# A change to a kernel

A Trainium2 kernel in raw Bass. Each change is traced through the code before it is run; then its result is given, and at the end why.

## The inputs

From the reference program:

~~~python
D_MODEL = 1024
BATCH = 1
SEQ = 1024
DEPTH = 1
MIX_WIDTH = D_MODEL
ATT_WIDTH = MIX_WIDTH // 2
RWKV_WIDTH = MIX_WIDTH - ATT_WIDTH
HD_ATT = 64
H_ATT = ATT_WIDTH // HD_ATT
HD_RWKV = 64
H_RWKV = RWKV_WIDTH // HD_RWKV
Q_LORA = 256
KV_LATENT = 128
IDX_HEADS = 8
IDX_DIM = 64
TOPK_MAX = 256
Q_BLOCK = 128
NUM_BUCKETS = 32
MAX_DISTANCE = 128
DECAY_LORA = 64
AAA_LORA = 64
GATE_LORA = 160
GN_EPS = 64e-5
ATT_COLS = Q_LORA + KV_LATENT + IDX_DIM + IDX_HEADS
RWKV_COLS = 3 * RWKV_WIDTH + DECAY_LORA + AAA_LORA + GATE_LORA
IN_COLS = ATT_COLS + RWKV_COLS
D_FF = -(-8 * D_MODEL // 768) * 256
NORM_EPS = 1e-6
CHUNK = 64
CONV_DIM = D_MODEL // 2
CONV_WIDTH = 3
N_HEADS = 8
NOPE_DIM = 64
ROPE_DIM = 32
V_DIM = 64
Q_LORA_2 = 384
KV_LORA = 256
ROPE_THETA = 10000.0
D_FF_2 = 2816
PLE_DIM = 256
EPS = 1e-6
QK_DIM = NOPE_DIM + ROPE_DIM
SPLIT_SIZES = (CONV_DIM, CONV_DIM, CONV_DIM, Q_LORA_2, KV_LORA, ROPE_DIM, D_MODEL, D_MODEL)
_drawn_inputs = setup_inputs
def setup_inputs(seed=0):
    out = dict(first_inputs(seed))
    for name, value in second_inputs(seed + 1).items():
        if name != "x":
            out[name + "_2"] = value
    return out
def setup_inputs(seed=0):
    import zlib
    import numpy as np
    out = dict(_drawn_inputs(seed))
    spreads = {}
    factors = {'ffn_post_norm': 2.845,
     'q_norm': 4.461,
     'kv_norm': 3.725,
     'idx_k_norm': 5.228,
     'w_decay_up': 8.0,
     'a0': 2.678,
     'k_k': 8.0,
     'ln_x_gain': 3.24,
     'ln_x_bias': 7.032,
     'g_q_lat_2': 8.0,
     'g_kv_lat_2': 8.0,
     'b_ffn_conv_2': 7.71}
    for name, (base, spread) in spreads.items():
        noise = np.random.default_rng([zlib.crc32(name.encode()), seed]).standard_normal(out[name].shape)
        drawn = base * np.exp(spread * noise) if base else spread * noise
        out[name] = __import__('jax').numpy.asarray(drawn.astype(out[name].dtype))
    for name, factor in factors.items():
        out[name] = (out[name] * factor).astype(out[name].dtype)
    return out
~~~

## The kernel

This version passes the check below. Parts that the changes do not touch are left out, as marked.

~~~python
import concourse.bass as bass
from concourse import mybir
import numpy as np
F = mybir.dt.float32
BF = mybir.dt.bfloat16
I32 = mybir.dt.int32
FR = mybir.dt.float32r
ALU = mybir.AluOpType
ACT = mybir.ActivationFunctionType
AX = mybir.AxisListType.X
MUL, ADD, SUB, MAX, POW = ALU.mult, ALU.add, ALU.subtract, ALU.max, ALU.pow
T, D, NT = 1024, 1024, 8
# ... lines 13 to 18 left out
SLOT = 2048
# ... lines 20 to 45 left out
    offs, at = {}, 0
# ... lines 47 to 61 left out
    def up(self, event=None, by=1):
        self.n += by
        if event is not None:
            self.marks[event] = self.n
        return self.sem, by
    def mark(self, event):
        self.marks[event] = self.n
    def at(self, event):
        return self.sem, max(self.marks.get(event, 1), 1) if self.counting else self.marks[event]
    def own(self):
        return self.sem, max(self.n, 1)
    counting = True
class Blank:
    def wait_ge(self, *a, **k):
        return self
# ... lines 77 to 81 left out
        self.nc, self.base, self.at, self.end = nc, base, a, b
# ... lines 83 to 102 left out
        before = self.held.get(i)
# ... lines 104 to 109 left out
    def free(self, b):
        signal, event = self.until_[b]
        return signal.at(event)
    def until(self, b, signal, event):
        self.until_[b] = (signal, event)
# ... lines 115 to 122 left out
NSLOT = 5
# ... lines 124 to 158 left out
def layout(nc, I, out):
    K = Plan()
    K.nc, K.I, K.out = nc, I, out
    table, hot, corner, offs = constants()
    K.offs = offs
    base = -(-nc.sbuf_base // 32) * 32
    TOTAL = 53200
    K.W1 = W1 = TOTAL
    K.W0 = W0 = NSLOT * SLOT + 2664
    K.M0 = M0 = W0 + 8192
    K.HI0 = HI0 = W0 + 16384
    K.region = region = lambda a, b: Region(nc, base, a, b)
    K.psum = nc.alloc_psum_tensor("psum", [128, 4096], F).ap()
    K.T, K.V, K.S, K.G = Signal(nc, "tensor_done"), Signal(nc, "vector_done"), Signal(nc, "scalar_done"), Signal(nc, "pool_done")
    K.D = {}
# ... lines 174 to 179 left out
    K.slots = [region(i * SLOT, (i + 1) * SLOT).take("slot", SLOT) for i in range(NSLOT)]
    K.raws = [region(i * 1024, (i + 1) * 1024).take("raw", 1024) for i in range(4)]
# ... lines 182 to 184 left out
    K.wpairs = [pair(HI0 + 8192 + i * 2048, "wcut", 1024) for i in range(3)]
    K.xpairs = [pair(HI0 + (22528, 14336, 15360, 16384)[i], "xcut", 512) for i in range(4)]
    gl = region(NSLOT * SLOT, W0)
    K.ident, K.cols, K.CF, K.nhalf, K.cst = [gl.take(n, w) for n, w in (
        ("ident", 128), ("cols", 112), ("CF", 176), ("nhalf", 64), ("cst", 16))]
    K.AB = gl.take("AB", 6, 8)
    K.st = gl.take("st", 64)
    K.GB, K.GB2 = gl.take("GB", 1024), gl.take("GBB", 1024)
    K.m8 = gl.take("m8", 8)
    K.C, at = {}, 0
    for n, w in VECTORS:
        K.C[n] = at
        at += w // 128
    K.table = lambda n: I["c_table"][:, offs[n][0]:offs[n][0] + offs[n][1]]
    K.x1d = nc.dram_tensor("x_one", [1024, 1024], F).ap()
    K.x2d = nc.dram_tensor("x_two", [1024, 1024], F).ap()
    K.pd = nc.dram_tensor("p_rows", [1025, 1536], F).ap()
    K.vbd = nc.dram_tensor("bias_rows", [8, 128, 1152], F)
    K.lat_d = nc.dram_tensor("latents", [128, 4096], F).ap()
    scr = region(W1 - 3488, W1)
    K.rows, K.rowsF = scr.take("rows", 128), scr.take("rowsF", 2, 128)
    K.cs, K.csz, K.th, K.sel = scr.take("cs", 8), scr.take("csz", 8, 32), scr.take("th", 8), scr.take("sel", 128)
    K.mrow = [scr.take("mrow", 256) for _ in range(2)]
    K.modc, K.nrow, K.relb = scr.take("modc", 48), scr.take("nrow", 2, 1024), scr.take("relb", 8)
    K.hT = region(W0, M0).take("hT", 8, 1024)
    r = region(M0, HI0)
    K.xt, K.sq = [r.take("xt", 1024) for _ in range(NT)], region(HI0, HI0 + 1024).take("sq", 1024)
    K.mixT = region(M0, HI0).take("mixT", 8, 1024)
    K.spill = region(M0, M0 + 4096).take("spill", 4096)
    def latents(a):
        return (a[:, 0:2048].rearrange("p (q n) -> p q n", q=2), a[:, 2048:3072].rearrange("p (q n) -> p q n", q=8), a[:, 3072:4096])
    K.cqT, K.ckv, K.ckvT = latents(K.spill)
    K.iqT = region(M0 + 4096, HI0).take("iqT", 4, 1024)
    r = region(HI0, W1 - 3488)
    K.scores, K.lora = r.take("scores", 4224), r.take("lora", 3, 1024)
    K.P3 = r.at
    K.stage = [r.take("stage", 8, 256) for _ in range(2)]
    K.rl = [r.take("rl", 1024) for _ in range(2)]
    K.ikT, K.att, K.iw = r.take("ikT", 1024), r.take("att", 8, 456), r.take("iw", 8, 8)
    K.kvB, K.ikB, K.zrow = r.take("kvB", 128), r.take("ikB", 64), r.take("zrow", 12)
    K.oh = r.take("oh", 1152)
    r = region(M0 + 4096, HI0)
    K.counts = [r.take("counted", 512, dt=BF) for _ in range(3)]
    K.over, K.tied, K.rank = r.take("over", 512, dt=BF), r.take("tied", 512, dt=BF), r.take("rank", 1024)
    K.maskb = region(HI0, HI0 + 2112).take("maskb", 2112, dt=BF)
    K.top = region(W1 - 48, W1).take("top", 8, 6)
    K.sqs3 = [region(a, a + 4 * n).take("squares", 4, n) for a, n in ((K.P3, 256), (K.P3 + 1024, 128), (K.P3 + 1536, 64))]
    K.lprev, K.ikk = K.rl[0], K.rl[1].rearrange("p (t n) -> p t n", t=8)
    lo, ph, spare, mlow = region(W0, M0), region(K.P3, W1 - 48), region(0, NSLOT * SLOT), region(M0, M0 + 4096)
# ... lines 234 to 238 left out
    K.MK, K.XX, K.TX, K.RR = five(lo, "MK", 2), five(lo, "XX", 2), heads(lo, "TX", 2), five(lo, "RR", 3)
    K.T1, later = heads(ph, "T1", 2), [ph.take("Pe", 512) for _ in range(2)]
    assert ph.at == K.P3 + 2048
    K.tmy, K.rowG, K.muV = ph.take("tmy", 512), ph.take("rowG", 2, 512), ph.take("muV", 512)
    assert ph.at == K.P3 + 4096
    K.wlo, K.wg0, K.wg1, K.mk = ph.take("wlo", 512), ph.take("wg", 512), ph.take("wg", 512), ph.take("mk", MASKS)
    K.muB, K.rowB, K.mx, K.prev = ph.take("muB", 1024), ph.take("rowB", 5, 512), ph.take("mx", 1024), ph.take("prev", 1024)
    K.sig, K.aa, K.Pi, K.kk, K.Pm, K.tmp = [ph.take(n, 512) for n in ("sig", "aa", "Pi", "kk", "Pm", "tmp")]
    K.Pes = [ph.take("Pe", 512)] + later
    K.PCs, K.sm, K.bon, K.H = ph.take("PC", 4, 8), ph.take("sm", 6, 8), ph.take("bon", 5, 8), ph.take("state", 4, 64)
    K.LV, K.rT = heads(spare, "LV", 2), [spare.take("rT", 4, 128) for _ in range(2)]
    assert spare.at == SLOT
    K.aT, K.bT, K.kT = [spare.take(n, 4, 128) for n in ("aT", "bT", "kT")]
    K.rT = [spare.take("rT", 4, 128)] + K.rT
    K.UT, K.Z = heads(spare, "UT", 2), heads(spare, "Z", 2)
    assert spare.at == 3 * SLOT
    K.SA = spare.take("SA", 2, 4, 64)
    K.Y, K.ysq, K.prevV = spare.take("Y", 512), spare.take("ysq", 512), spare.take("prevV", 512)
    K.gt = K.ysq
    K.vb, K.bt, K.kn = [[(mlow if i < (3, 3, 2)[k] else spare).take(n, 512) for i in range(4)] for k, n in enumerate(("vrow", "brow", "krow"))]
    mb = offs["cum"][0]
    K.mask = lambda n: K.mk[:, offs[n][0] - mb:offs[n][0] - mb + offs[n][1]]
    K.id64 = K.mask("id64")
    K.mk_src = I["c_table"][:, mb:mb + MASKS]
    r = region(W0, M0)
    K.back = r.take("spill", 4096)
    K.cqT2, K.ckv2, K.ckvT2 = latents(K.back)
    K.wuk, K.wuv = r.take("wuk", 8, 64), r.take("wuv", 8, 64)
    r, mid, last = region(HI0 + 4224, W1), region(2 * SLOT, 4 * SLOT), region(4 * SLOT, 5 * SLOT)
    K.qT1 = [r.take("qTa", 1024) for _ in range(2)]
    K.kT1 = [r.take("kTa", 1024)]
    assert r.at == K.P3
    K.Mh = [r.take("Mh", 1024) for _ in range(2)]
    K.Lg = [r.take("Lg", 1024) for _ in range(2)]
    K.idbf, K.s1 = r.take("idbf", 64, dt=BF), r.take("sa", 4, 8)
# ... lines 274 to 291 left out
    lo, r = region(W0, M0), region(H0, W1)
# ... lines 293 to 324 left out
def bank(K, b, n=1):
    return K.psum[:, b * 512:(b + n) * 512]
# ... lines 327 to 419 left out
def proj_tensor(pe, K):
# ... lines 421 to 428 left out
    for t in range(NT):
# ... lines 430 to 433 left out
        for k in range(8):
            o = bank(K, b + k // 4)[:, k % 4 * 128:k % 4 * 128 + 128]
            tr = pe.transpose(o, K.xt[t][:, k * 128:(k + 1) * 128], K.ident)
# ... lines 437 to 573 left out
def proj_vector(v, K):
# ... lines 575 to 638 left out
    for i in range(len(ROW_STEPS) + 1):
        if i == 4:
            for m in (1, 2):
                L = K.lora[0:(128, 128, 32)[m], m, :]
# ... lines 643 to 824 left out
def proj_scalar(s, K):
# ... lines 826 to 846 left out
    for k in SCALED_BY_ACT:
        s.activation(K.hT[:, k, :], K.hT[:, k, :], ACT.Identity, scale=K.AB[:, 0, k:k + 1],
                     bias=K.AB[:, 1, k:k + 1]).then_inc(*S.up(("hT", k)))
# ... lines 850 to 876 left out
    s.dma_start(K.vbd.ap(), K.oh[0:8, :].unsqueeze(1).to_broadcast([8, 128, 1152])).then_inc(*D["bias"].up("bias", 16))
# ... lines 878 to 887 left out
def lora_scalar(s, K, m):
    M, b = LORA[m][2:]
    s.wait_ge(*K.T.at(("lora", m)))
    s.activation(K.lora[0:M, m, :], bank(K, b, 2)[0:M, :], ACT.Copy).then_inc(*K.S.up(("lora", m)))
def low_scalar(s, K, m):
    L = K.lora[0:(64, 128, 32)[m], m, :]
    s.wait_ge(*K.V.at(("shift", m)))
    s.activation(L, L, ACT.Tanh, scale=0.5 if m else 1.0).then_inc(*K.S.up(("gate tanh", m)))
def lat_scalar(s, K, step, b):
# ... lines 897 to 900 left out
    if step[0] == "turn":
        ts_ = slice(step[1] * 128, (step[1] + 1) * 128)
        s.wait_ge(*T.at(step))
        s.activation(K.ckvT[:, ts_], p[:, 512:640], ACT.Copy).then_inc(*S.up())
        s.activation(K.ikT[:, ts_], p[:, 640:768], ACT.Copy).then_inc(*S.up(step))
    elif step[0] == "iq":
        if step[1] % 2:
            s.wait_ge(*T.at(step))
            s.activation(K.iqT[:, step[1], :], p, ACT.Copy).then_inc(*S.up(step))
# ... lines 910 to 916 left out
def row_scalar(s, K, step, b):
# ... lines 918 to 924 left out
    s.activation(K.stage[i][:, t, :], bank(K, b)[:, 0:256], ACT.Copy).then_inc(*K.S.up(step))
# ... lines 926 to 993 left out
def rwkv_rows(sp, K):
# ... lines 995 to 998 left out
    sp.wait_ge(*D["bias"].at("bias"))
# ... lines 1000 to 1063 left out
def free_tensor(pe, K, t, j):
# ... lines 1065 to 1069 left out
    if j == 0:
        pe.wait_ge(*S.at(("turned", t, 3)))
# ... lines 1072 to 1126 left out
def free_scalar(s, K, t, j):
# ... lines 1128 to 1130 left out
    if j == 2:
        s.wait_ge(*T.at(("X0", t)))
        s.activation(K.LV[i].rearrange("p a q n -> p a (q n)"), p[:, :, 0:256], ACT.Copy).then_inc(*S.up())
        s.activation(X[:, :, 0:256], p[:, :, 256:512], ACT.Copy).then_inc(*S.up(("X0", t)))
    if j in (4, 6, 8, 10, 12):
# ... lines 1136 to 1138 left out
        s.activation(X[:, :, o:512], p[:, :, o:512], ACT.Copy).then_inc(*S.up(("XX", t, n)))
    if j == 13:
        s.wait_ge(*T.at(("U", t)))
        s.activation(K.Z[i].rearrange("p a q n -> p a (q n)"), p[:, :, 0:256], ACT.Copy).then_inc(*S.up())
        s.activation(K.UT[i].rearrange("p a q n -> p a (q n)"), p[:, :, 256:512], ACT.Copy).then_inc(*S.up(("U", t)))
# ... lines 1144 to 1160 left out
def state_tensor(pe, K, t, j):
# ... lines 1162 to 1205 left out
    if j == 11:
        pe.wait_ge(*V.at(("gated", t)))
        pe.wait_ge(*B.free(7))
        for q in range(4):
            h = slice(q * 128, (q + 1) * 128)
            tr = pe.transpose(bank(K, 7)[:, h], K.Y[:, h], K.ident)
        tr.then_inc(*T.up(("yT", t)))
        B.until(7, S, ("mix", t))
def state_vector(v, K, t, j):
# ... lines 1215 to 1235 left out
    if j == 6:
        v.wait_ge(*V.own())
        v.tensor_tensor(h8(Y), h8(Y), b8(sm[:, 2, :]), SUB).then_inc(*V.up(("centred", t)))
# ... lines 1239 to 1243 left out
    if j == 8:
        v.wait_ge(*G.at(("yr", t)))
        v.tensor_tensor(h8(Y), h8(Y), b8(sm[:, 4, :]), MUL).then_inc(*V.up(("scaled", t)))
# ... lines 1247 to 1250 left out
def state_scalar(s, K, t, j):
    T, V, S = K.T, K.V, K.S
    if j == 5:
# ... lines 1254 to 1256 left out
        s.activation(K.Y.rearrange("p (q a n) -> p a q n", q=4, a=2), both(K, 4)[:, :, 0:256].rearrange("p a (q n) -> p a q n", q=4),
                     ACT.Copy).then_inc(*S.up(("Y", t)))
# ... lines 1259 to 1263 left out
    if j == 9:
        s.wait_ge(*T.at(("out gate", t)))
        s.wait_ge(*V.at(("yv", t)))
        s.activation(K.gt, bank(K, 7), ACT.Copy).then_inc(*S.up(("out gate", t)))
    if j == 11:
        s.wait_ge(*T.at(("yT", t)))
        s.activation(K.mixT[:, 4:8, t * 128:(t + 1) * 128], bank(K, 7).rearrange("p (q n) -> p q n", q=4), ACT.Copy).then_inc(*S.up(("mix", t)))
def state_pool(g, K, t, j):
# ... lines 1272 to 1283 left out
    if j == 9:
        g.wait_ge(*V.at(("scaled", t)))
# ... lines 1286 to 1288 left out
def front_tensor(pe, K, t, j):
# ... lines 1290 to 1311 left out
    if j in (5, 6):
        src = ((K.Pes[t % 3], V, "a"), (K.Pm, V, "r"), (K.kn[t % 4], V, "k"), (K.bt[t % 4], G, "b"))
        for i in range(2 * j - 10, 2 * j - 8):
# ... lines 1315 to 1317 left out
            for q in range(4):
                tr = pe.transpose(p[:, q * 128:(q + 1) * 128], x_[:, q * 128:(q + 1) * 128], K.ident)
            tr.then_inc(*T.up(("turned", t, i)))
            B.until(7, S, ("turned", t, i))
def front_vector(v, K, t, j):
# ... lines 1323 to 1325 left out
    if j in (0, 1):
# ... lines 1327 to 1331 left out
        else:
            v.wait_ge(*D["rb"].at("rb"))
            v.wait_ge(*D["bias"].at("bias"))
# ... lines 1335 to 1373 left out
def front_scalar(s, K, t, j):
    T, V, S, G = K.T, K.V, K.S, K.G
    p = bank(K, 7)
    if j == 0:
        s.wait_ge(*V.at(("low", t, 0)))
        s.activation(K.sig, K.sig, ACT.Tanh, scale=0.5).then_inc(*S.up(("low", t, 0)))
    if j == 1:
        s.wait_ge(*V.at(("low", t, 1)))
        s.activation(K.aa, K.aa, ACT.Tanh, scale=0.5).then_inc(*S.up(("low", t, 1)))
        s.wait_ge(*S.own())
        s.activation(K.aa, K.aa, ACT.Identity, scale=0.5, bias=K.cst[:, 0:1]).then_inc(*S.up(("aa", t)))
    if j == 2:
# ... lines 1386 to 1388 left out
        if t:
            s.wait_ge(*T.at(("turned", t - 1, 1)))
            s.wait_ge(*V.at(("krow", t - 1)))
            s.wait_ge(*G.at(("brow", t - 1)))
        s.activation(K.Pm, p, ACT.Exp, bias=K.mask("shift")[:, 0:1]).then_inc(*S.up())
        s.activation(K.Pi, p, ACT.Exp, scale=-1.0, bias=K.mask("shift")[:, 1:2]).then_inc(*S.up(("Pi", t)))
    if j == 3:
        s.wait_ge(*V.at(("Pe", t)))
        s.activation(K.Pes[t % 3], K.Pes[t % 3], ACT.Exp, bias=K.mask("shift")[:, 2:3]).then_inc(*S.up(("Pe", t)))
        s.wait_ge(*T.at(("tot", t)))
        s.activation(K.PCs[:, t % 4, :], p[:, 0:8], ACT.Exp, bias=K.mask("shift")[:, 3:4]).then_inc(*S.up(("PC", t)))
# ... lines 1400 to 1403 left out
    if j in (5, 6):
        for i in range(2 * j - 10, 2 * j - 8):
# ... lines 1406 to 1408 left out
            s.wait_ge(*T.at(("turned", t, i)))
            s.activation(flat4(dst), p, ACT.Copy).then_inc(*S.up(("turned", t, i)))
VALUES, VALUES_FIRST = 6, 7
def keys_pool(g, K, t):
    G = K.G
    g.wait_ge(*K.D["raw"].at(t))
    g.tensor_tensor(K.prev, K.prev, K.mx, SUB).then_inc(*G.up())
    g.wait_ge(*G.own())
    g.tensor_tensor(K.prev, K.prev, K.muB, MUL).then_inc(*G.up(("mixed", t)))
def front_pool(g, K, t, j):
# ... lines 1419 to 1423 left out
    if j == (VALUES if t else VALUES_FIRST):
# ... lines 1425 to 1427 left out
        g.tensor_tensor(K.prevV, K.prevV, vt, SUB).then_inc(*G.up())
# ... lines 1429 to 1518 left out
def query_tensor(pe, K, q, j, b):
    T, V, S, B = K.T, K.V, K.S, K.bank
    w = K.slots[0][:, 0:1024].rearrange("p (k c) -> p k c", k=2)
    hs = tokens(j % 2)
# ... lines 1523 to 1565 left out
def turned_tensor(pe, K, r, par):
    T, V, S, B = K.T, K.V, K.S, K.bank
    t = ATT[r][1]
    L = K.Lg[2 * (r % 3) + par]
    pe.wait_ge(*V.at(("norm", r, par)))
    for g0 in range(0, t + 1, 4):
        b = 4 + g0 // 4
        pe.wait_ge(*B.free(b))
        for k in range(g0, min(t + 1, g0 + 4)):
            tr = pe.transpose(bank(K, b)[:, (k - g0) * 128:(k - g0 + 1) * 128], L[:, k * 128:(k + 1) * 128], K.ident)
        tr.then_inc(*T.up(("turn", r, par, g0)))
# ... lines 1577 to 1614 left out
def query_vector(v, K, q, j, b):
    if j >= 2:
        v.wait_ge(*K.T.at(("query", q, j)))
        v.tensor_copy(K.kT1[q % 2][:, tokens(j % 2)], bank(K, b)).then_inc(*K.V.up(("query", q, j)))
def query_scalar(s, K, q, j, b):
    if j < 2:
        s.wait_ge(*K.T.at(("query", q, j)))
        s.activation(K.qT1[q % 2][:, tokens(j % 2)], bank(K, b), ACT.Copy, scale=0.125).then_inc(*K.S.up(("query", q, j)))
def largest_vector(v, K, r, par):
# ... lines 1624 to 1631 left out
    v.tensor_tensor_reduce(out=K.Lg[i][:, 0:W], in0=bank(K, 2 * par, 2)[:, 0:W], in1=K.Mh[h % 4][:, 896 - 128 * t:896 - 128 * t + W],
                           scale=1.0, scalar=-3e38, op0=ADD, op1=MAX, accum_out=K.s1[:, 0, i:i + 1]).then_inc(*V.up(("max", r, par)))
    v.wait_ge(*V.own())
    v.tensor_scalar(K.s1[:, 1, i:i + 1], K.s1[:, 0, i:i + 1], -1.0, None, MUL).then_inc(*V.up(("negmax", r, par)))
def normed_vector(v, K, r):
# ... lines 1637 to 1641 left out
    for par in range(2):
        L = K.Lg[i + par][:, 0:W]
        v.tensor_scalar(L, L, K.s1[:, 3, i + par:i + par + 1], None, MUL).then_inc(*V.up(("norm", r, par)))
def att_vector(v, K):
    T, V, S, D = K.T, K.V, K.S, K.D
    fence(v, K, "rwkv")
    v.tensor_scalar(K.idbf, K.ident, -NEG, None, MUL).then_inc(*V.up("maskb"))
# ... lines 1649 to 1665 left out
def turned_scalar(s, K, r, par):
# ... lines 1667 to 1670 left out
    for g0 in range(0, t + 1, 4):
        n = min(t + 1, g0 + 4) - g0
        s.wait_ge(*T.at(("turn", r, par, g0)))
        s.activation(K.pT[2 * (r % 2) + par][:, g0:g0 + n, :].rearrange("p a b -> p (a b)"), bank(K, 4 + g0 // 4)[:, 0:n * 128],
                     ACT.Copy).then_inc(*S.up(("pT", r, par, g0)))
    S.mark(("pT", r, par))
def weights_scalar(s, K, r, par):
# ... lines 1678 to 1680 left out
    L = K.Lg[i][:, 0:W]
    s.activation(L, L, ACT.Exp, bias=K.s1[:, 1, i:i + 1], accum_out=K.s1[:, 2, i:i + 1]).then_inc(*S.up(("exp", r, par)))
def att_scalar(s, K):
# ... lines 1684 to 1687 left out
    for t in range(1, NT, 2):
        s.wait_ge(*T.at(("values", t)))
        s.activation(K.Va[:, t, :], bank(K, t if t < 4 else 11 - t), ACT.Copy).then_inc(*S.up(("values", t)))
# ... lines 1691 to 1718 left out
def stream_load(sp, K, name, n):
    src, kt, cols = K.streams[name][n]
    N = K.stream_at[name] + n
    if N >= 4:
        sp.wait_ge(*K.V.at(("cut", *K.spec_of[N - 4])))
# ... lines 1724 to 1730 left out
def weight_pair(K, name, n):
    kt, cols = K.streams[name][n][1:]
    return [a[:, 0:kt * cols].rearrange("p (k c) -> p k c", k=kt) for a in K.wpairs[(K.stream_at[name] + n) % 3]]
def cut_weight(v, K, N):
# ... lines 1735 to 1737 left out
    hi, lo = [a[:, 0:kt * cols] for a in K.wpairs[N % 3]]
    v.wait_ge(*K.D[f"r{N % 4}"].at((name, n)))
    if N >= 3:
        v.wait_ge(*K.T.at(("used", *K.spec_of[N - 3])))
    v.tensor_copy(hi, raw).then_inc(*K.V.up())
    v.wait_ge(*K.V.own())
    v.tensor_tensor(lo, raw, hi.bitcast(F), SUB).then_inc(*K.V.up(("cut", name, n)))
def cut_to(v, K, name, n, last=None):
    N = K.stream_at[name] + n
# ... lines 1747 to 1750 left out
def product3(pe, outs, a, bs, start, stop):
    (ah, al), n = a, len(outs)
    for i in range(n):
        pe.matmul(outs[i], al, bs[i][0], start=start, stop=False, skip_group_check=True)
    for i in range(n):
        pe.matmul(outs[i], ah, bs[i][0], start=False, stop=False, skip_group_check=True)
    for i in range(n):
        mm = pe.matmul(outs[i], ah, bs[i][1], start=False, stop=stop, skip_group_check=True)
    return mm
def tokens(h):
    return slice(h * 512, (h + 1) * 512)
def channel_block(pe, K, name, n, b, hs=(0, 1)):
    pe.wait_ge(*K.V.at(("cut", name, n)))
    for h in hs:
        pe.wait_ge(*K.bank.free(b + h))
    wh, wl = weight_pair(K, name, n)
    for k in range(8):
        if n == 0:
            for h in hs:
                pe.wait_ge(*K.V.at(("split", name, h, k)))
        mm = product3(pe, [bank(K, b + h) for h in hs], (wh[:, k, :], wl[:, k, :]),
                      [(K.hi[:, k, tokens(h)], K.lo[:, k, tokens(h)]) for h in hs], k == 0, k == 7)
    mm.then_inc(*K.T.up(("used", name, n)))
def split_scalar(s, K, name, src, hs, ks=range(8)):
    s.wait_ge(*K.V.at(("turned out", name, hs[-1])))
    s.wait_ge(*K.S.at(("turned out", name, hs[-1])))
    for k in ks:
        a = slice(hs[0] * 512, hs[-1] * 512 + 512)
        s.activation(K.hi[:, k, a], src[:, k, a], ACT.Copy).then_inc(*K.S.up(("split", name, hs[-1], k)))
def split_vector(v, K, name, src, hs, ks=range(8)):
    for k in ks:
        a = slice(hs[0] * 512, hs[-1] * 512 + 512)
        v.wait_ge(*K.S.at(("split", name, hs[-1], k)))
        v.tensor_tensor(K.lo[:, k, a], src[:, k, a], K.hi[:, k, a].bitcast(F), SUB).then_inc(*K.V.up(("split", name, hs[-1], k)))
        for h in hs:
            K.V.mark(("split", name, h, k))
LATEST = 9
def rows_tensor(pe, K, name, parts, late=None):
    T, V, B = K.T, K.V, K.bank
    nf = sum(parts)
    for n in range(2 * nf):
# ... lines 1792 to 1794 left out
        if late is not None and n == parts[0]:
            late(pe, K)
        pe.wait_ge(*V.at(("xcut", name, n)))
        pe.wait_ge(*V.at(("cut", name, n)))
        hi, lo = K.xpairs[n % 4]
        wh, wl = weight_pair(K, name, n)
        for i in range(4):
# ... lines 1802 to 1805 left out
            mm = product3(pe, [bank(K, b) for b in bs], (hi[:, c], lo[:, c]), [(wh[:, 0, tokens(h)], wl[:, 0, tokens(h)]) for h in range(2)],
# ... lines 1807 to 1810 left out
        T.mark(("used", name, n))
# ... lines 1812 to 1816 left out
def rows_scalar(s, K, name, parts, hook, func=ACT.Copy, late=None):
    T, S = K.T, K.S
    nf = sum(parts)
    for n in range(-2, 2 * nf):
        g, f = divmod(n, nf)
        m = n + 2
        if m < 2 * nf:
# ... lines 1824 to 1826 left out
            s.activation(K.xpairs[m % 4][0], K.rows_src[name](m % nf)[:, tokens(m // nf)], ACT.Copy).then_inc(*S.up(("xhi", name, m)))
# ... lines 1828 to 1830 left out
        if f + 1 in (parts[0], nf):
            p = 0 if f < parts[0] else 1
            for i in range(4):
                t = 4 * g + i
                for h in range(2):
                    if K.row_out[name][p][h] is S:
                        s.wait_ge(*T.at(("row", name, p, t)))
                        K.rows_before(s, name, t)
                        s.activation(K.row_y[name][:, t, tokens(h)], bank(K, 2 * i + h), func if p == 0 else ACT.Copy).then_inc(
                            *S.up(("row", name, p, t, h)))
        if late is not None and n + 1 == parts[0]:
# ... lines 1842 to 1844 left out
def rows_vector(v, K, name, parts, hook, last=None, late=None):
    T, V, S = K.T, K.V, K.S
    nf = sum(parts)
    for n in range(-2, 2 * nf):
        g, f = divmod(n, nf)
        m = n + 2
        if m < 2 * nf:
            hi, lo = K.xpairs[m % 4]
            v.wait_ge(*S.at(("xhi", name, m)))
            v.tensor_tensor(lo, K.rows_src[name](m % nf)[:, tokens(m // nf)], hi.bitcast(F), SUB).then_inc(*V.up(("xcut", name, m)))
# ... lines 1855 to 1858 left out
        if f + 1 in (parts[0], nf):
            p = 0 if f < parts[0] else 1
            for i in range(4):
                t = 4 * g + i
                for h in range(2):
                    if K.row_out[name][p][h] is V:
                        y = K.row_y[name][:, t, tokens(h)]
# ... lines 1866 to 1872 left out
        if late is not None and n + 1 == parts[0]:
# ... lines 1874 to 1881 left out
class Post:
    def __init__(self, name, rows, part, gb, src, dst, y, xbufs, sq, turned, a, b, after):
        self.name, self.rows, self.part, self.gb, self.src, self.dst, self.y, self.xbufs = name, rows, part, gb, src, dst, y, xbufs
        self.sq, self.turned, self.a, self.b, self.after = sq, turned, a, b, after
    def x(self, t):
        return self.xbufs[t % 4]
    def total(self, t):
        return self.y[:, t, :] if self.a is None else self.x(t)
def post_load(sp, K, P, t):
    if t >= 4:
        sp.wait_ge(*K.V.at(("sum", P.name, t - 4)))
        if P.a is not None:
            sp.wait_ge(*K.D[f"xo{t % 4}"].at((P.name, t - 4)))
            sp.wait_ge(*K.S.at(("normed", P.name, t - 4)))
# ... lines 1896 to 1902 left out
def post_mean(v, K, P, t):
    v.wait_ge(*K.S.at(("ss", P.name, t)))
    variance(v, K, ("v", P.name, t), K.st[:, t:t + 1], 1024, 1e-6)
def post_sum(v, K, P, t):
    V = K.V
    v.wait_ge(*K.G.at(("r", P.name, t)))
    v.scalar_tensor_tensor(P.y[:, t, :], P.y[:, t, :], K.st[:, 16 + t:17 + t], P.gb, MUL, MUL).then_inc(*V.up())
    v.wait_ge(*V.own())
    v.wait_ge(*K.D[f"xs{t % 4}"].at((P.name, t)))
    v.tensor_tensor(P.total(t), P.x(t), P.y[:, t, :], ADD).then_inc(*V.up(("sum", P.name, t)))
def post_mean2(v, K, P, t):
    if P.a is not None:
        v.wait_ge(*K.S.at(("ss2", P.name, t)))
        variance(v, K, ("v2", P.name, t), K.st[:, 32 + t:33 + t], 1024, 1e-6)
def post_square(s, K, P, t):
    S = K.S
    for h in range(2):
        E = K.row_out[P.rows][P.part][h]
        s.wait_ge(*E.at(("row", P.rows, P.part, t, h)))
    s.wait_ge(*S.own())
    s.activation(P.sq, P.y[:, t, :], ACT.Square, accum_out=K.st[:, t:t + 1]).then_inc(*S.up(("ss", P.name, t)))
def post_square2(s, K, P, t):
    if P.a is not None:
        s.wait_ge(*K.V.at(("sum", P.name, t)))
        s.wait_ge(*K.S.own())
        s.activation(P.sq, P.x(t), ACT.Square, accum_out=K.st[:, 32 + t:33 + t]).then_inc(*K.S.up(("ss2", P.name, t)))
def post_norm(s, K, P, t):
    if P.a is not None:
        s.wait_ge(*K.G.at(("r2", P.name, t)))
        s.activation(P.y[:, t, :], P.x(t), ACT.Copy, scale=K.st[:, 48 + t:49 + t]).then_inc(*K.S.up(("normed", P.name, t)))
def post_pool(g, K, P):
    for t0 in (0, 4):
        for n in range(t0, t0 + 5):
            if n < t0 + 4:
                power(g, K, ("r", P.name, n), ("v", P.name, n), K.st[:, 16 + n:17 + n], K.st[:, n:n + 1])
            if n > t0 and P.a is not None:
                power(g, K, ("r2", P.name, n - 1), ("v2", P.name, n - 1), K.st[:, 47 + n:48 + n], K.st[:, 31 + n:32 + n])
def post_turn(pe, K, P, t, bs):
    T, V, S, B = K.T, K.V, K.S, K.bank
    src = P.y[:, t, :]
    pe.wait_ge(*(V.at(("sum", P.name, t)) if P.a is None else S.at(("normed", P.name, t))))
    for b in bs:
        pe.wait_ge(*B.free(b))
    K.turn_bank[P.name, t] = bs
    for k in range(8):
        tr = pe.transpose(bank(K, bs[k // 4])[:, k % 4 * 128:k % 4 * 128 + 128], src[:, k * 128:(k + 1) * 128], K.ident)
    tr.then_inc(*T.up(("hT", P.name, t)))
    B.until(bs[0], V, ("hT", P.name, t))
    B.until(bs[1], S, ("hT", P.name, t))
def post_out_vector(v, K, P, t):
    v.wait_ge(*K.T.at(("hT", P.name, t)))
    p = bank(K, K.turn_bank[P.name, t][0])
    ts_ = slice(t * 128, (t + 1) * 128)
    if P.a is None:
        v.tensor_copy(P.turned[:, 0:4, ts_], p.rearrange("p (k n) -> p k n", k=4)).then_inc(*K.V.up(("hT", P.name, t)))
    else:
        for k in range(4):
            v.tensor_scalar(P.turned[:, k, ts_], p[:, k * 128:(k + 1) * 128], K.AB[:, P.a, k:k + 1],
                            K.AB[:, P.b, k:k + 1] if P.b is not None else 0.0, MUL, ADD).then_inc(*K.V.up(("hT", P.name, t)))
    if t % 4 == 3:
        K.V.mark(("turned out", P.after, t // 4))
def post_out_scalar(s, K, P, t):
    s.wait_ge(*K.T.at(("hT", P.name, t)))
    p = bank(K, K.turn_bank[P.name, t][1])
    ts_ = slice(t * 128, (t + 1) * 128)
    if P.a is None:
        s.activation(P.turned[:, 4:8, ts_], p.rearrange("p (k n) -> p k n", k=4), ACT.Copy).then_inc(*K.S.up(("hT", P.name, t)))
    else:
        for k in range(4, 8):
            s.activation(P.turned[:, k, ts_], p[:, (k - 4) * 128:(k - 3) * 128], ACT.Identity, scale=K.AB[:, P.a, k:k + 1],
                         bias=K.AB[:, P.b, k:k + 1] if P.b is not None else 0.0).then_inc(*K.S.up(("hT", P.name, t)))
    if t % 4 == 3:
        K.S.mark(("turned out", P.after, t // 4))
def beside_vector(v, K, P, t0, f):
    t = f // 2
    if f % 2 == 0:
        if t < 4:
            post_mean(v, K, P, t0 + t)
        if 1 <= t <= 4:
            post_mean2(v, K, P, t0 + t - 1)
    elif t < 4:
        post_sum(v, K, P, t0 + t)
def beside_scalar(s, K, P, t0, f):
    t = f // 2
    if f % 2 == 0:
        if t < 4:
            post_square(s, K, P, t0 + t)
        if 1 <= t <= 4:
            post_norm(s, K, P, t0 + t - 1)
    elif t < 4:
        post_square2(s, K, P, t0 + t)
def beside_sync(sp, K, P, t0, f):
    t = f // 2
    if f % 2 and t < 4:
        post_store(sp, K, P, t0 + t)
    if f % 2 == 0 and 1 <= t <= 4 and t0 == 0:
        post_load(sp, K, P, t + 3)
def tail_vector(v, K, P, outs=False):
    for n in range(4, NT + 3):
        if n < NT:
            post_mean(v, K, P, n)
            if outs:
                post_out_vector(v, K, P, n - 4)
        if 5 <= n <= NT:
            post_sum(v, K, P, n - 1)
        if 6 <= n <= NT + 1:
            post_mean2(v, K, P, n - 2)
        if n >= 7 and P.turned is not None:
            post_out_vector(v, K, P, n - 3)
def tail_scalar(s, K, P, outs=False):
    for n in range(4, NT + 4):
        if n < NT:
            post_square(s, K, P, n)
            if outs:
                post_out_scalar(s, K, P, n - 4)
        if 5 <= n <= NT:
            post_square2(s, K, P, n - 1)
        if 6 <= n <= NT + 1:
            post_norm(s, K, P, n - 2)
        if n >= 8 and P.turned is not None:
            post_out_scalar(s, K, P, n - 4)
def beside(name, g0, t0):
    def at(part):
        def hook(eng, K, g, f):
            if g == g0:
                part(eng, K, K.posts[name], t0, f)
        return hook
    return at(beside_vector), at(beside_scalar), at(beside_sync)
class Split:
    def __init__(self, K):
        self.f0, self.f1 = K.f0, K.f1
# ... lines 2034 to 2066 stand in the diff
        b = 2 * (n % 4)
        if n >= 3:
            channel_block(pe, K, "ffn", n, b)
        E = K.V if n % 2 else K.S
        K.bank.until(b, E, ("hidden", n))
        K.bank.until(b + 1, E, ("hidden", n))
def ffn_vector(v, K):
    ffn_start_vector(v, K, "ffn", K.posts["p1"])
    for f in range(NM):
        cut_to(v, K, "ffn", 2 * f + 3, "down")
        o = K.fS[:, f, 0:1024]
        v.wait_ge(*K.S.at(("hidden", 2 * f)))
        v.wait_ge(*K.T.at(("used", "ffn", 2 * f + 1)))
        v.tensor_tensor(o, o, bank(K, 2 * ((2 * f + 1) % 4), 2), MUL).then_inc(*K.V.up(("hidden", 2 * f + 1)))
def ffn_scalar(s, K):
    ffn_start_scalar(s, K, "ffn", K.posts["p1"])
    for f in range(NM):
        if f == 16:
            stored(s, K, "p1")
        s.wait_ge(*K.T.at(("used", "ffn", 2 * f)))
        s.activation(K.fS[:, f, 0:1024], bank(K, 2 * (2 * f % 4), 2), ACT.Silu).then_inc(*K.S.up(("hidden", 2 * f)))
def ffn2_tensor(pe, K):
    ffn_start_tensor(pe, K, "ffn2", K.posts["p3"])
    for n in range(2 * NM):
        b = 2 * (n % 4)
        if n >= 3:
            channel_block(pe, K, "ffn2", n, b)
        K.bank.until(b, K.V, ("conv", n))
        K.bank.until(b + 1, K.V, ("conv", n))
def cf(K, j, m):
    return K.CF[:, j * 44 + m:j * 44 + m + 1]
def ffn2_vector(v, K):
    T, V, S = K.T, K.V, K.S
    ffn_start_vector(v, K, "ffn2", K.posts["p3"])
    for f in range(NM):
        for j in range(2):
            n, m = 2 * f + j, f + 22 * j
            cut_to(v, K, "ffn2", n + 2, "down2")
            B, p = K.tbf if j else K.fS[:, f, 0:1024], bank(K, 2 * (n % 4), 2)
            v.wait_ge(*S.at(("centre", n)))
            v.scalar_tensor_tensor(B[:, 1:1024], p[:, 0:1023], cf(K, 1, m), B[:, 1:1024], MUL, ADD).then_inc(*V.up())
            v.wait_ge(*V.own())
            v.scalar_tensor_tensor(B[:, 2:1024], p[:, 0:1022], cf(K, 0, m), B[:, 2:1024], MUL, ADD).then_inc(*V.up(("conv", n)))
        v.wait_ge(*S.at(("gelu", f)))
        v.wait_ge(*V.own())
        v.tensor_tensor(K.fS[:, f, 0:1024], K.fS[:, f, 0:1024], K.tbf, MUL).then_inc(*V.up(("hidden2", f)))
def ffn2_scalar(s, K):
    T, V, S = K.T, K.V, K.S
    ffn_start_scalar(s, K, "ffn2", K.posts["p3"])
    for f in range(NM):
        if f == 16:
            stored(s, K, "p3")
        for j in range(2):
            n, m = 2 * f + j, f + 22 * j
            B, p = K.tbf if j else K.fS[:, f, 0:1024], bank(K, 2 * (n % 4), 2)
            s.wait_ge(*T.at(("used", "ffn2", n)))
            if j and f:
                s.wait_ge(*V.at(("hidden2", f - 1)))
            s.activation(B, p, ACT.Identity, scale=cf(K, 2, m), bias=cf(K, 3, m)).then_inc(*S.up(("centre", n)))
            if j == 0:
                s.wait_ge(*V.at(("conv", n)))
                s.activation(B, B, ACT.Gelu_apprx_tanh).then_inc(*S.up(("gelu", f)))
LAT2 = {"q": (0, 384), "k": (384, 288)}
# ... lines 2130 to 2138 left out
def lat2_sync(sp, K):
    I, D, T, V = K.I, K.D, K.T, K.V
    sp.wait_ge(*V.at(("cut", "down", 2 * NM - 1)))
# ... lines 2142 to 2145 left out
    sp.wait_ge(*T.at(("used", "down", 2 * NM - 1)))
# ... lines 2147 to 2162 left out
def lat2_tensor(pe, K):
    T, V, S, D, B = K.T, K.V, K.S, K.D, K.bank
    P = K.posts["p2"]
    for t in range(4):
        post_turn(pe, K, P, t, (2 * t, 2 * t + 1))
    for t in range(4):
        lat2_block(pe, K, "q", t)
    for t in range(4, NT):
        post_turn(pe, K, P, t, (4 + 2 * (t % 2), 5 + 2 * (t % 2)))
# ... lines 2172 to 2176 left out
    pe.transpose(bank(K, 0)[:, 0:8], K.pos_f[0:8, :], K.ident[0:8, 0:8]).then_inc(*T.up("pos"))
# ... lines 2178 to 2180 left out
    pe.wait_ge(*V.at("q normed"))
    for t in range(NT):
        pe.wait_ge(*B.free(t))
        for j in range(3):
            tr = pe.transpose(bank(K, t)[:, j * 128:(j + 1) * 128], K.lat[:, t, j * 128:(j + 1) * 128], K.ident)
        tr.then_inc(*T.up(("qlT", t)))
        B.until(t, S if t % 2 else V, ("qlT", t))
def lat2_turn_k(pe, K):
    T, V, S, B = K.T, K.V, K.S, K.bank
    for t in range(NT):
        if t % 4 == 0:
            pe.wait_ge(*V.at(("k normed", t // 4)))
        pe.wait_ge(*B.free(t))
        for j in range(2):
            tr = pe.transpose(bank(K, t)[:, j * 128:(j + 1) * 128], K.lat[:, t, 384 + j * 128:512 + j * 128], K.ident)
        tr.then_inc(*T.up(("klT", t)))
# ... lines 2197 to 2215 left out
def lat2_rows_scalar(s, K, key, ts):
    T, S = K.T, K.S
    o, n = LAT2[key]
    for t in range(ts.start + 1, ts.stop, 2):
        s.wait_ge(*T.at(("lat2", key, t)))
        s.activation(K.lat[:, t, o:o + n], bank(K, t)[:, 0:n], ACT.Copy).then_inc(*S.up(("lat2", key, t)))
HALVES = (slice(0, 4), slice(4, 8))
def lat2_vector(v, K):
# ... lines 2224 to 2232 left out
    lat2_norm(v, K, ("q",), slice(0, 8), 0, 384, "q normed")
# ... lines 2234 to 2254 left out
    lat2_norm(v, K, ("k", 0), HALVES[0], 384, 256, ("k normed", 0))
# ... lines 2256 to 2262 left out
    lat2_norm(v, K, ("k", 1), HALVES[1], 384, 256, ("k normed", 1))
# ... lines 2264 to 2267 left out
    for o, x_, y_, op in ((0, k1, k2, SUB), (16, k2, k1, ADD)):
# ... lines 2269 to 2274 left out
def lat2_scalar(s, K):
# ... lines 2276 to 2283 left out
    for t in range(1, NT, 2):
        s.wait_ge(*T.at(("qlT", t)))
        for j in range(3):
            s.activation(K.qlT[:, j, t * 128:(t + 1) * 128], bank(K, t)[:, j * 128:(j + 1) * 128], ACT.Copy,
                         scale=col(K, "q_lat", j)).then_inc(*S.up(("qlT", t)))
# ... lines 2289 to 2295 left out
def lat2_keys_scalar(s, K):
    T, S = K.T, K.S
    for t in range(1, NT, 2):
        s.wait_ge(*T.at(("klT", t)))
        for j in range(2):
            s.activation(K.kvlT[:, j, t * 128:(t + 1) * 128], bank(K, t)[:, j * 128:(j + 1) * 128], ACT.Copy,
                         scale=col(K, "kv_lat", j)).then_inc(*S.up(("klT", t)))
# ... lines 2303 to 2321 left out
def up_tensor(pe, K, key):
# ... lines 2323 to 2342 left out
    for t in range(NT):
        b = t
        pe.wait_ge(*B.free(b))
        for h in range(4):
            tr = pe.transpose(bank(K, b)[0:96, h * 128:(h + 1) * 128], K.qkb[:, t, h * 96:(h + 1) * 96], K.ident)
        tr.then_inc(*T.up(("turn2", *key, t)))
# ... lines 2349 to 2356 left out
def up_vector(v, K, key):
# ... lines 2358 to 2361 left out
    if key[0] == "q2":
# ... lines 2363 to 2373 left out
        v.tensor_tensor(q1, R[0], R[1], SUB).then_inc(*V.up())
# ... lines 2375 to 2387 left out
def up_scalar(s, K, key):
    T, V, S = K.T, K.V, K.S
    up_before(s, K, key)
    if key[0] == "q2":
        for t in range(1, NT, 2):
            s.wait_ge(*T.at((*key, t)))
            s.activation(K.qkb[:, t, :], bank(K, t)[:, 0:384], ACT.Copy).then_inc(*S.up((*key, t)))
        if key[1] == 0:
            lat2_keys_scalar(s, K)
    else:
        for t in range(NT):
            s.wait_ge(*V.at(("k2", key[1], t)))
            s.activation(K.Vv[:, t, :].rearrange("p (h n) -> p h n", h=4), bank(K, t).rearrange("p (h n) -> p h n", h=4)[:, :, 64:128],
                         ACT.Copy).then_inc(*S.up((*key, t)))
    dst = K.qT if key[0] == "q2" else K.kT2
    for t in range(1, NT, 2):
        s.wait_ge(*T.at(("turn2", *key, t)))
        s.activation(dst[0:96, :, t * 128:(t + 1) * 128], bank(K, t)[0:96, :].rearrange("p (h n) -> p h n", h=4), ACT.Copy).then_inc(
            *S.up(("turn2", *key, t)))
AHEAD = 5
def gates_ahead_vector(v, K, r):
    if r == LAST2:
        cut_to(v, K, "gates", 0, "w_o")
    if r == LAST2 + 1:
        v.wait_ge(*K.T.at(("turn2", 1, LAST2 - 2, 1)))
        split_vector(v, K, "gates", K.hT2, (0, 1), (0, 1, 2, 3))
def gates_ahead_scalar(s, K, r):
    if AHEAD <= r < AHEAD + 5:
# ... lines 2416 to 2418 left out
        split_scalar(s, K, "gates", K.hT2, (0, 1), (r - AHEAD,))
# ... lines 2420 to 2434 left out
def turned2_tensor(pe, K, hh, r, par):
    T, V, S, B = K.T, K.V, K.S, K.bank
    t = ROUNDS2[r][0]
    L = K.Lg2[2 * (r % 3) + par]
    pe.wait_ge(*V.at(("norm2", hh, r, par)))
    for g0 in range(0, t + 1, 4):
        b = 4 + g0 // 4
        pe.wait_ge(*B.free(b))
        for k in range(g0, min(t + 1, g0 + 4)):
            tr = pe.transpose(bank(K, b)[:, (k - g0) * 128:(k - g0 + 1) * 128], L[:, k * 128:(k + 1) * 128], K.ident)
        tr.then_inc(*T.up(("turn2", hh, r, par, g0)))
# ... lines 2446 to 2476 left out
def largest2_vector(v, K, hh, r, par):
# ... lines 2478 to 2482 left out
    v.tensor_tensor_reduce(out=K.Lg2[i][:, 0:W], in0=bank(K, 2 * par, 2)[:, 0:W], in1=K.crn[:, 1024 - W:1024], scale=1.0, scalar=-3e38,
# ... lines 2484 to 2486 left out
def normed2_vector(v, K, hh, r):
# ... lines 2488 to 2492 left out
    for par in range(2):
        L = K.Lg2[i + par][:, 0:W]
# ... lines 2495 to 2515 left out
def turned2_scalar(s, K, hh, r, par):
# ... lines 2517 to 2520 left out
    for g0 in range(0, t + 1, 4):
        n = min(t + 1, g0 + 4) - g0
        s.wait_ge(*T.at(("turn2", hh, r, par, g0)))
        s.activation(K.pT2[2 * (r % 2) + par][:, g0:g0 + n, :].rearrange("p a b -> p (a b)"), bank(K, 4 + g0 // 4)[:, 0:n * 128],
                     ACT.Copy).then_inc(*S.up(("pT2", hh, r, par, g0)))
    S.mark(("pT2", hh, r, par))
def weights2_scalar(s, K, hh, r, par):
# ... lines 2528 to 2530 left out
    L = K.Lg2[i][:, 0:W]
    s.activation(L, L, ACT.Exp, bias=K.s2[:, 1, i:i + 1], scale=SC, accum_out=K.s2[:, 2, i:i + 1]).then_inc(*S.up(("exp2", hh, r, par)))
# ... lines 2533 to 2558 left out
def gates_tensor(pe, K):
    T, V, S, D, B = K.T, K.V, K.S, K.D, K.bank
    for n in range(12):
        b = 2 * (n % 4)
        channel_block(pe, K, "gates", n, b)
        for b_ in (b, b + 1):
            B.until(b_, S if n % 3 == 0 else V, ("gate", n))
    for q in range(8):
        for j, xT in enumerate((K.yaT, K.obT)):
            n = 12 + 2 * q + j
            channel_block(pe, K, "gates", n, 4 * j)
# ... lines 2570 to 2592 left out
def gates_vector(v, K):
    T, V, S = K.T, K.V, K.S
    split_vector(v, K, "gates", K.hT2, (0, 1), (4, 5, 6, 7))
    cut_to(v, K, "gates", 1, "w_o")
    for q in range(4):
# ... lines 2598 to 2602 left out
        v.wait_ge(*T.at(("used", "gates", 3 * q + 1)))
# ... lines 2604 to 2612 left out
        v.wait_ge(*T.at(("used", "gates", 3 * q + 2)))
# ... lines 2614 to 2628 left out
def gates_scalar(s, K):
# ... lines 2630 to 2632 left out
    for q in range(4):
        if q == 3:
            s.wait_ge(*V.at(tb_before(K, q)))
        s.wait_ge(*T.at(("used", "gates", 3 * q)))
        s.activation(K.tb[q % 3], bank(K, 2 * (3 * q % 4), 2), ACT.Copy).then_inc(*S.up(("gate", 3 * q)))
    for m in range(16):
        s.wait_ge(*V.at(tb_before(K, 4 + m)))
        s.wait_ge(*T.at(("used", "gates", 12 + m)))
# ... lines 2641 to 2643 left out
def ple_start_tensor(pe, K):
# ... lines 2645 to 2648 left out
    for t in range(NT):
        pe.wait_ge(*B.free(t))
        pe.transpose(bank(K, t)[:, 0:128], K.pin[:, t, 0:128], K.ident)
        pe.transpose(bank(K, t)[:, 128:256], K.pin[:, t, 128:256], K.ident).then_inc(*T.up(("ppT", t)))
# ... lines 2653 to 2778 left out
def sync_program(sp, K):
# ... lines 2780 to 2788 left out
    sp.wait_ge(*T.at(("used", "ffn", 2 * NM - 1)))
# ... lines 2790 to 2807 left out
    sp.wait_ge(*T.at(("used", "ffn2", 2 * NM - 1)))
# ... lines 2809 to 2818 left out
def build(nc, I, out):
# ... lines 2820 to 2831 left out
    def down_ready(s, f, g, m):
        s.wait_ge(*V.at(("hidden", 2 * f + 1)))
        if 1 <= m < 4:
            s.wait_ge(*T.at(("used", "ffn", 2 * NM - 1)))
    def w_o_ready(s, f, g, m):
        s.wait_ge(*V.at(("product", 2 * f + 1)))
        if 1 <= m < 4:
            s.wait_ge(*T.at(("used", "gates", 27)))
    def down2_ready(s, f, g, m):
        s.wait_ge(*V.at(("hidden2", NM - 1 if m == 0 else f)))
        if 1 <= m < 4:
            s.wait_ge(*T.at(("used", "ffn2", 2 * NM - 1)))
    def ple_ready(s, f, g, m):
        if f < 8:
            s.wait_ge(*V.at(("turned out", "ple", g)))
            s.wait_ge(*S.at(("turned out", "ple", g)))
# ... lines 2848 to 2887 left out
~~~

## The check

Each version is built for the chip and then run in the instruction-level simulator with its race detector on. The run must end, and the outputs must be finite and agree with the reference within bounds. A version can fail by a data race, a semaphore race, a deadlock, NaN or inf, wrong values, a read of memory that it has not written, or a refusal by the build. The simulator fills memory that was never written with NaN and refuses most reads of bytes that still belong to an earlier tile. The race detector takes semaphore waits and drains, with what follows from them, as order. Queue order serves between TensorE's matmuls and transposes, except in the row-tile case below; on another engine it does not order a compute instruction's write after an earlier compute instruction's read, whatever the distance. It also counts as data races, when nothing orders them, two engines on one PSUM bank and 32-partition quadrant, reads included; two matmuls from different row tiles of one tiling mode into one bank and quadrant; and two Pool instructions in which different Q7 cores both read or both write the same 16 partitions, the cores being counted from each operand's start partition. A wait on an engine's compute instruction covers its earlier compute instructions. Most reads of SBUF or PSUM bytes last written under another tensor's name are refused, padding included.

## Change 1, to the kernel above

~~~diff
--- before.py
+++ after.py
@@ -2034,33 +2034,81 @@
     def __getitem__(self, key):
         p_, f_, s_ = key
         return self.f0[p_, f_, s_] if f_ < 16 else self.f1[p_, f_ - 16, s_]
+TURN_BANKS = (1, 3, 5, 6, 7), (6, 7)
+def turn_block(pe, K, P, h, k, b):
+    for t in range(4 * h, 4 * h + 4):
+        if k == 0:
+            pe.wait_ge(*K.S.at(("normed", P.name, t)))
+        if t == 4 * h:
+            pe.wait_ge(*K.bank.free(b))
+        tr = pe.transpose(bank(K, b)[:, t % 4 * 128:t % 4 * 128 + 128], P.y[:, t, k * 128:(k + 1) * 128], K.ident)
+    tr.then_inc(*K.T.up(("turned block", P.name, h, k)))
+    K.turn_bank[P.name, h, k] = b
+    K.bank.until(b, K.V, ("scaled block", P.name, h, k))
 def ffn_start_tensor(pe, K, name, P):
-    for t in range(4):
-        post_turn(pe, K, P, t, (2 * t, 2 * t + 1))
-    channel_block(pe, K, name, 0, 0, (0,))
-    channel_block(pe, K, name, 1, 2, (0,))
-    post_turn(pe, K, P, 4, (6, 7))
-    channel_block(pe, K, name, 2, 4, (0,))
-    post_turn(pe, K, P, 5, (1, 3))
-    post_turn(pe, K, P, 6, (6, 7))
-    post_turn(pe, K, P, 7, (1, 3))
     for n in range(3):
-        channel_block(pe, K, name, n, 2 * n, (1,))
+        pe.wait_ge(*K.V.at(("cut", name, n)))
+    for h in range(2):
+        ahead = len(TURN_BANKS[h])
+        for k in range(ahead):
+            turn_block(pe, K, P, h, k, TURN_BANKS[h][k])
+        for n in range(3):
+            pe.wait_ge(*K.bank.free(2 * n + h))
+        for k in range(8):
+            pe.wait_ge(*K.V.at(("split", name, h, k)))
+            for n in range(3):
+                wh, wl = weight_pair(K, name, n)
+                mm = product3(pe, [bank(K, 2 * n + h)], (wh[:, k, :], wl[:, k, :]), [(K.hi[:, k, tokens(h)], K.lo[:, k, tokens(h)])],
+                              k == 0, k == 7)
+                if h and k == 7:
+                    mm.then_inc(*K.T.up(("used", name, n)))
+            if k + ahead < 8:
+                turn_block(pe, K, P, h, k + ahead, TURN_BANKS[h][k % ahead])
+def scaled_vector(v, K, P, h, k):
+    v.wait_ge(*K.T.at(("turned block", P.name, h, k)))
+    v.tensor_scalar(P.turned[:, k, tokens(h)], bank(K, K.turn_bank[P.name, h, k]), K.AB[:, P.a, k:k + 1],
+                    K.AB[:, P.b, k:k + 1] if P.b is not None else 0.0, MUL, ADD).then_inc(*K.V.up(("scaled block", P.name, h, k)))
+def low_vector(v, K, P, h, k):
+    if k == 0:
+        scaled_vector(v, K, P, h, 0)
+    if k < 7:
+        scaled_vector(v, K, P, h, k + 1)
+    v.wait_ge(*K.V.at(("scaled block", P.name, h, k)))
+    v.wait_ge(*K.S.at(("split", P.after, h, k)))
+    v.tensor_tensor(K.lo[:, k, tokens(h)], P.turned[:, k, tokens(h)], K.hi[:, k, tokens(h)].bitcast(F), SUB).then_inc(
+        *K.V.up(("split", P.after, h, k)))
+def high_scalar(s, K, P, h, k):
+    s.wait_ge(*K.V.at(("scaled block", P.name, h, k)))
+    s.activation(K.hi[:, k, tokens(h)], P.turned[:, k, tokens(h)], ACT.Copy).then_inc(*K.S.up(("split", P.after, h, k)))
 def ffn_start_vector(v, K, name, P):
     cut_to(v, K, name, 2)
-    for t in range(4):
-        post_out_vector(v, K, P, t)
-    v.wait_ge(*K.S.at(("turned out", name, 0)))
-    split_vector(v, K, name, P.turned, (0,))
-    tail_vector(v, K, P)
-    v.wait_ge(*K.S.at(("turned out", name, 1)))
-    split_vector(v, K, name, P.turned, (1,))
+    for k in range(8):
+        low_vector(v, K, P, 0, k)
+        if 1 <= k:
+            if k in (1, 2, 4, 6):
+                if k >= 4:
+                    post_mean2(v, K, P, k // 2 + 2)
+                post_mean(v, K, P, 4 + (1, 2, 4, 6).index(k))
+            if k in (2, 3, 5, 7):
+                post_sum(v, K, P, 4 + (2, 3, 5, 7).index(k))
+    for t in (6, 7):
+        post_mean2(v, K, P, t)
+    for k in range(8):
+        low_vector(v, K, P, 1, k)
 def ffn_start_scalar(s, K, name, P):
-    for t in range(4):
-        post_out_scalar(s, K, P, t)
-    split_scalar(s, K, name, P.turned, (0,))
-    tail_scalar(s, K, P)
-    split_scalar(s, K, name, P.turned, (1,))
+    for k in range(8):
+        high_scalar(s, K, P, 0, k)
+        if k in (1, 2, 4, 5):
+            post_square(s, K, P, 4 + (1, 2, 4, 5).index(k))
+        if k in (3, 4, 6):
+            post_square2(s, K, P, 4 + (3, 4, 6).index(k))
+        if k in (5, 7):
+            post_norm(s, K, P, 4 + (5, 7).index(k))
+    post_square2(s, K, P, 7)
+    for t in (6, 7):
+        post_norm(s, K, P, t)
+    for k in range(8):
+        high_scalar(s, K, P, 1, k)
 def ffn_tensor(pe, K):
     ffn_start_tensor(pe, K, "ffn", K.posts["p1"])
     for n in range(2 * NM):
~~~

### Trace

**1. The diff, in order.**
- `TURN_BANKS`: transpose banks (1,3,5,6,7) for token half 0 and (6,7) for half 1.
- `turn_block`: four 128x128 transposes of `P.y` into one bank for one channel block k. Waits on "normed" and the bank; signals T "turned block"; sets `turn_bank` under a three-part key.
- `ffn_start_tensor`: cut waits first, then per half and per k the products of n=0..2 into banks 2n+h, with turns running ahead.
- `scaled_vector`, `low_vector`: VectorE scales every block into `P.turned`, then writes `K.lo`.
- `high_scalar`: ScalarE writes `K.hi`.
- `ffn_start_vector`, `ffn_start_scalar`: the posts of t=4..7 are interleaved with half 0; half 1 follows.

**2. PSUM banks, half 0.** Turns k=0..4 fill 1,3,5,6,7, each after `K.bank.free(b)`. Products wait free(0), free(2), free(4). After product k=0, turn 5 goes to `TURN_BANKS[0][0]`=1, whose last mark is ("scaled block",h0,k0). Likewise turn 6 uses bank 3 after scaled 1, and turn 7 uses bank 5 after scaled 2. No bank holds a product and a turn together.

**3. Banks, half 1.** Turns k=0,1 use 6 and 7, freed by scaled (0,3) and (0,4). Products need 1,3,5, freed by scaled (0,5), (0,6), (0,7). Turns 2..7 alternate 6,7, each waiting on scaled k-2. Afterwards `ffn_tensor` at n=3 takes banks 6,7: free is scaled (1,6) and (1,7). Banks 0..5 get their "hidden" or "conv" marks for n<3. ScalarE reads no turn bank any more, so each bank needs only the VectorE wait.

**4. Accumulation groups.** The first matmul in each product bank has `start` true at k=0. Could an interleaved transpose clear a group? The Trainium skill's PSUM page confines a first matmul's clearing to its own 2 KiB bank, and step 2 separates the banks. Three open groups lie in three different banks. This closes.

**5. Completion marks.** "used" n is raised at h=1, k=7, on the `hi`-weight by `lo`-data matmul. In-order TensorE completion makes it cover both halves, so ffn's read of banks 2n and 2n+1 is covered. The cut of weight n=3 waits ("used",name,0), which exists, and the wpair is no longer read then.

**6. Does PE, VectorE and ScalarE lock on turns and splits?** V at k=0 does scaled 0, scaled 1, then waits split 0. S does high 0 after scaled 0. PE product 0 follows lo 0 and then turn 5; V asks for scaled 5 only at k=4. Half 1: V k=0 needs turns 0,1, both issued ahead; V k=1 needs turn 2, issued after product 0, which needs lo 0 from V k=0. Middle trip k=4: scaled 5 needs turn 5, issued after product 3, which needs lo 3, already issued. Last: turn 7 follows product 5, needing lo 5, while scaled 7 is asked for at V k=6. No cycle.

**7. Do the interleaved posts lock?** Pool order for the second half is r4, r5, r2(4), r6, r2(5), r7, r2(6), r2(7).
- V: mean4 at k=1; mean5, sum4 at k=2; sum5 at k=3; mean2(4), mean6 at k=4; sum6 at k=5; mean2(5), mean7 at k=6; sum7 at k=7; then mean2(6), mean2(7).
- S: sq4 at k=1; sq5 at k=2; sq2(4) at k=3; sq6, sq2(5) at k=4; sq7, norm4 at k=5; sq2(6) at k=6; norm5 at k=7; then sq2(7), norm6, norm7.

sum6 needs r6, behind r2(4); mean2(4) is at V k=4, before sum6. sum7 needs r7, behind r2(5); mean2(5) precedes mean7 at k=6. S k=3 sq2(4) needs sum4 at V k=2, which needs ss5 at S k=2. S k=4 sq2(5) needs sum5 at V k=3; V k=3's lo 3 needs high 3, which precedes. norm4 at S k=5 needs r2(4), fed by V k=4, while V k=4's own scalar waits (split 4, ss2 4, ss6) are all at S k≤4. norm5 at S k=7 needs V k=6, whose waits are split 6, ss2(5), ss7. At the tail, sq2(7) needs sum7, then mean2(7) needs ss2(7), then norm7. Everything advances.

**8. Startup waits.** PE now waits all three cuts before any turn. VectorE issues `cut_to(v, K, name, 2)` before anything that needs a turn; the cuts need loads and earlier "used" marks only. No new cycle. The sync engine's omitted lines sit against the same VectorE order: cuts to 2, sums 4..7, then cut 3.

**9. RAW of the split.** `low_vector` reads `P.turned` written on its own queue; `wait_ge(*K.V.at(("scaled block", ...)))` covers it, as it must since the VectorE page says queue order alone does not make a read-after-write safe. It reads `K.hi` after S "split". PE waits V ("split",name,h,k); `P.after` equals `name`, since the removed pair `split_scalar`/`post_out_scalar` matched those names.

**10. WAR and WAW on `P.turned`, `K.hi`, `K.lo`.** Could these overlay data of the preceding rows product, such as xpairs? The first scaled block follows a transpose, and that follows every earlier PE product in TensorE order. Those products waited on "xcut", which waited on "xhi", so earlier V and S reads of the source are covered, on their own queues too. V's cuts are covered by PE's cut waits, and S work up to norm 3 by "normed".

Half 1 now writes `K.hi` and `K.lo` while `P.y[4..7]` is still being transposed. Is `P.y` under them? The allocation is left out; the old code wrote half 0 of all eight k while `P.y[4..7]` was live, and half-1 `P.turned` token blocks before later y tiles were turned. The printed lines give no overlap.

**11. Overwriting later.** ffn's first `K.fS` write waits ("used",...,0). That follows turn 7 of half 1 in PE order and the wait on V split (1,7), which follows S split (1,7). So `P.y`, `P.turned` and the splits' reads are finished, wherever `fS` lies.

**12. `P.sq` and `P.y`.** Both squares wait `S.own()`, so interleaved high writes cause no unordered rewrite of `sq`. norm t writes `y[t]` after r2, after v2, after V's sum read; S's earlier square read is covered through ss. PE waits "normed" for all four tiles at k=0, and later k follow that in order.

**13. Legality and names.** The tensor_scalar reads one fp32 PSUM bank of 512 columns, with `[128,1]` fp32 scalars from `K.AB`, or 0.0 where b is absent. VectorE already used `AB` columns 0..3; columns 4..7 were read by ScalarE, and the `AB` writer is left out. "turned out" and "hT" for p1 and p3 are gone; the printed users are the removed calls and the ple path, which has its own key. An unseen user cannot be judged.

**14. Weighing.** No fault is established. The riskiest new access is turn 5..7 reusing banks 1,3,5 just before half 1's products; `pe.wait_ge(*K.bank.free(2 * n + h))` against the new scaled marks closes it. The second is the Pool order against the interleaved sums, closed in step 7. The forecast is a pass, with a remainder for unseen aliases or removed events.

Verdict before the run: it passes the check (chance of passing: 86 in 100).

### Result

The version passed the check. It also gave the right result on a Trainium2 chip.

## Why change 1 passed

A near version failed with a data race:

~~~text
PsumBankConflict: PSUM bank conflict (core 0): Activation READ(psum) and the earlier DVE READ(psum) both use PSUM bank 1, partitions 0-31, and nothing orders them: the earlier instruction is DVE instruction #1230 and engine Activation is only synchronized with DVE instructions through #1229.
[cut]
~~~

From that version to this one:

~~~diff
--- before.py
+++ after.py
@@ -2045,5 +2045,5 @@
     tr.then_inc(*K.T.up(("turned block", P.name, h, k)))
     K.turn_bank[P.name, h, k] = b
-    K.bank.until(b, K.V, ("split", P.after, h, k))
+    K.bank.until(b, K.V, ("scaled block", P.name, h, k))
 def ffn_start_tensor(pe, K, name, P):
     for n in range(3):
@@ -2065,19 +2065,24 @@
             if k + ahead < 8:
                 turn_block(pe, K, P, h, k + ahead, TURN_BANKS[h][k % ahead])
-def block_vector(v, K, P, h, k):
-    a, p = P.turned[:, k, tokens(h)], bank(K, K.turn_bank[P.name, h, k])
+def scaled_vector(v, K, P, h, k):
     v.wait_ge(*K.T.at(("turned block", P.name, h, k)))
-    v.tensor_scalar(a, p, K.AB[:, P.a, k:k + 1], K.AB[:, P.b, k:k + 1] if P.b is not None else 0.0, MUL, ADD).then_inc(*K.V.up())
-    v.wait_ge(*K.V.own())
+    v.tensor_scalar(P.turned[:, k, tokens(h)], bank(K, K.turn_bank[P.name, h, k]), K.AB[:, P.a, k:k + 1],
+                    K.AB[:, P.b, k:k + 1] if P.b is not None else 0.0, MUL, ADD).then_inc(*K.V.up(("scaled block", P.name, h, k)))
+def low_vector(v, K, P, h, k):
+    if k == 0:
+        scaled_vector(v, K, P, h, 0)
+    if k < 7:
+        scaled_vector(v, K, P, h, k + 1)
+    v.wait_ge(*K.V.at(("scaled block", P.name, h, k)))
     v.wait_ge(*K.S.at(("split", P.after, h, k)))
-    v.tensor_tensor(K.lo[:, k, tokens(h)], a, K.hi[:, k, tokens(h)].bitcast(F), SUB).then_inc(*K.V.up(("split", P.after, h, k)))
-def block_scalar(s, K, P, h, k):
-    s.wait_ge(*K.T.at(("turned block", P.name, h, k)))
-    s.activation(K.hi[:, k, tokens(h)], bank(K, K.turn_bank[P.name, h, k]), ACT.Identity, scale=K.AB[:, P.a, k:k + 1],
-                 bias=K.AB[:, P.b, k:k + 1] if P.b is not None else 0.0).then_inc(*K.S.up(("split", P.after, h, k)))
+    v.tensor_tensor(K.lo[:, k, tokens(h)], P.turned[:, k, tokens(h)], K.hi[:, k, tokens(h)].bitcast(F), SUB).then_inc(
+        *K.V.up(("split", P.after, h, k)))
+def high_scalar(s, K, P, h, k):
+    s.wait_ge(*K.V.at(("scaled block", P.name, h, k)))
+    s.activation(K.hi[:, k, tokens(h)], P.turned[:, k, tokens(h)], ACT.Copy).then_inc(*K.S.up(("split", P.after, h, k)))
 def ffn_start_vector(v, K, name, P):
     cut_to(v, K, name, 2)
     for k in range(8):
-        block_vector(v, K, P, 0, k)
+        low_vector(v, K, P, 0, k)
         if 1 <= k:
             if k in (1, 2, 4, 6):
@@ -2090,8 +2095,8 @@
         post_mean2(v, K, P, t)
     for k in range(8):
-        block_vector(v, K, P, 1, k)
+        low_vector(v, K, P, 1, k)
 def ffn_start_scalar(s, K, name, P):
     for k in range(8):
-        block_scalar(s, K, P, 0, k)
+        high_scalar(s, K, P, 0, k)
         if k in (1, 2, 4, 5):
             post_square(s, K, P, 4 + (1, 2, 4, 5).index(k))
@@ -2104,5 +2109,5 @@
         post_norm(s, K, P, t)
     for k in range(8):
-        block_scalar(s, K, P, 1, k)
+        high_scalar(s, K, P, 1, k)
 def ffn_tensor(pe, K):
     ffn_start_tensor(pe, K, "ffn", K.posts["p1"])
~~~

The easiest place to break is the reader side of a turn bank, which holds one whole transposed block for a half. In this version only VectorE reads it: `scaled_vector` runs `tensor_scalar` from `bank(K, K.turn_bank[P.name, h, k])` into `P.turned`. `high_scalar` first waits `K.V.at(("scaled block", P.name, h, k))` and then copies `P.turned`, not PSUM. So ScalarE and VectorE never meet in that bank, and `K.bank.until(b, K.V, ("scaled block", P.name, h, k))` is a complete release before the next turn or product.

The near version had two readers. `block_vector` and `block_scalar` each read the same bank after a wait on T ("turned block") alone. The message shows an Activation read and a DVE read of bank 1, partitions 0-31, with Activation synchronized only through DVE #1229 while the read is #1230. Bank 1 is the first of `TURN_BANKS`; the pair is likely the k=0 reads. The rule is in the check's text and the PSUM skill page: two engines on one bank and quadrant conflict, reads included.

The interleaved posts also hold: sum6 needs r6 behind r2(4), and `post_mean2` for tile 4 is issued at k=4, before sum6 at k=5.

The trace in hindsight. The forecast was right. Step 3 decided it with "ScalarE reads no turn bank any more"; step 9 adds the wait on the written `P.turned`. Steps 6 and 7 trace the waits and find no cycle.

Step 4 is incomplete rather than wrong: it cites step 2, which separates the banks for half 0 only. In half 1 the products are in 1, 3 and 5 and the turns in 6 and 7, as step 3 shows.

Step 11 holds on both paths: for ffn2 the first `K.fS` write waits ("used", "ffn2", 0), which has the same order.

Steps 10 and 13 rested on left-out allocations and the `AB` writer; the pass settles those doubts for the simulator. Step 13 is false in one part: the removed calls and the ple path are not the only printed users of "turned out". `split_scalar`, still called with "gates", waits on it too, under its own key, so nothing breaks.

To carry over. When a PSUM evacuation is split between VectorE and ScalarE, check that no two of their reads share a bank and quadrant without a wait; having one engine read PSUM and the other read its SBUF copy behind that engine's signal is enough here.
